# A change to a kernel

A Trainium2 kernel in raw Bass for eight cores. Each change is traced through the code before it is run; then its result is given, and at the end why.

## The inputs

From the reference program:

~~~python
D_MODEL = 2048
BATCH = 8
SEQ = 2048
DEPTH = 1
N_MEM = 256
HEAD_DIM = 128
ROPE_THETA = 500000.0
ROT_DIM = HEAD_DIM // 4
EPS = 1e-6
NEG = -1e30
DSWA_GROUPS = ((128, 1), (512, 4), (2048, 16))
DSWA_HEADS_PER_GROUP = 2
DSWA_HEADS = DSWA_HEADS_PER_GROUP * len(DSWA_GROUPS)
DSWA_WIDTH = DSWA_HEADS * HEAD_DIM
DSWA_OUT = DSWA_HEADS_PER_GROUP * HEAD_DIM
HY_WIDTH = 3 * D_MODEL // 8
HY_ORDER = 2
HY_SHORT = 3
HY_EMB = 33
HY_FILTER_HIDDEN = 64
HY_FAST_DECAY = 0.3
HY_SLOW_DECAY = 1.5
HY_TARGET = 1e-2
MEM_HEADS = 4
MEM_WIDTH = MEM_HEADS * HEAD_DIM
N_BRANCH = 3
D_FF = 256 * ((8 * D_MODEL // 3 + 255) // 256)
IN_WIDTH = 3 * DSWA_WIDTH + (HY_ORDER + 1) * HY_WIDTH + MEM_WIDTH + N_BRANCH * D_MODEL
IN_SPLITS = (DSWA_WIDTH, 2 * DSWA_WIDTH, 3 * DSWA_WIDTH,
             3 * DSWA_WIDTH + (HY_ORDER + 1) * HY_WIDTH,
             3 * DSWA_WIDTH + (HY_ORDER + 1) * HY_WIDTH + MEM_WIDTH)
F32 = jnp.float32
def setup_inputs(seed: int = 0) -> dict:
    key = jax.random.key(seed)
    ks = iter(jax.random.split(key, 48))
    def nrm(shape, scale):
        return scale * jax.random.normal(next(ks), shape, jnp.float32)
    def gain(shape):
        return 1.0 + 0.02 * jax.random.normal(next(ks), shape, jnp.float32)
    Lr = DEPTH
    Hf = HY_FILTER_HIDDEN
    return {
        'x': nrm((BATCH, SEQ, D_MODEL), 1.0),
        'mem': nrm((BATCH, N_MEM, D_MODEL), 1.0),
        'g_ff1': gain((Lr, D_MODEL)),
        'w_ff1_in': nrm((Lr, D_MODEL, 2 * D_FF), D_MODEL ** -0.5),
        'w_ff1_out': nrm((Lr, D_FF, D_MODEL), D_FF ** -0.5),
        'g_mix': gain((Lr, D_MODEL)),
        'w_in': nrm((Lr, D_MODEL, IN_WIDTH), D_MODEL ** -0.5),
        'a_gq': gain((Lr, HEAD_DIM)),
        'a_gk': gain((Lr, HEAD_DIM)),
        'hy_conv_w': nrm((Lr, HY_SHORT, (HY_ORDER + 1) * HY_WIDTH), HY_SHORT ** -0.5),
        'hy_conv_b': nrm((Lr, (HY_ORDER + 1) * HY_WIDTH), 0.02),
        'hy_f_w1': nrm((Lr, HY_EMB, Hf), HY_EMB ** -0.5),
        'hy_f_b1': nrm((Lr, Hf), 0.02),
        'hy_f_w2': nrm((Lr, Hf, Hf), Hf ** -0.5),
        'hy_f_b2': nrm((Lr, Hf), 0.02),
        'hy_f_w3': nrm((Lr, Hf, Hf), Hf ** -0.5),
        'hy_f_b3': nrm((Lr, Hf), 0.02),
        'hy_f_w4': nrm((Lr, Hf, HY_ORDER * 2 * HY_WIDTH), 0.1 * Hf ** -0.5),
        'hy_f_freq': gain((Lr, Hf)),
        'hy_bias': nrm((Lr, HY_ORDER, HY_WIDTH), 0.1),
        'g_mem': gain((Lr, D_MODEL)),
        'w_mem_kv': nrm((Lr, D_MODEL, 2 * MEM_WIDTH), D_MODEL ** -0.5),
        'm_gq': gain((Lr, HEAD_DIM)),
        'm_gk': gain((Lr, HEAD_DIM)),
        'w_br_a': nrm((Lr, DSWA_OUT, D_MODEL), DSWA_OUT ** -0.5),
        'w_br_b': nrm((Lr, HY_WIDTH, D_MODEL), HY_WIDTH ** -0.5),
        'w_br_c': nrm((Lr, MEM_WIDTH, D_MODEL), MEM_WIDTH ** -0.5),
        'w_out': nrm((Lr, D_MODEL, D_MODEL), D_MODEL ** -0.5),
        'g_ff2': gain((Lr, D_MODEL)),
        'w_ff2_in': nrm((Lr, D_MODEL, 2 * D_FF), D_MODEL ** -0.5),
        'w_ff2_out': nrm((Lr, D_FF, D_MODEL), D_FF ** -0.5),
        'g_post': gain((Lr, D_MODEL)),
    }
~~~

## The kernel

This version passes the check below. Parts that the changes do not touch are left out, as marked.

~~~python
import contextlib
import math
import numpy as np
import ml_dtypes
import concourse.bass as bass
import concourse.mybir as mybir
from concourse.bass_utils import run_bass_kernel_spmd
F32 = mybir.dt.float32
BF16 = mybir.dt.bfloat16
AF = mybir.ActivationFunctionType
ALU = mybir.AluOpType
D = 2048
S = 2048
DFF = 5632
NMEM = 256
EPS = 1e-6
INW = 11264
HYW = 768
NFFT = 4096
ENGS = ("pe", "act", "dve", "pool", "sp")
QUEUES = ("sp", "act", "pool")
BYTES = {F32: 4, BF16: 2}
class Res:
    __slots__ = ("lw", "rd", "rdd")
    def __init__(self, inherit=()):
        self.lw = None
        self.rd = {}
        self.rdd = []
        for p in inherit:
            self.note(p)
    def note(self, p):
        if p.dma:
            self.rdd.append(p)
        else:
            k = (p.lane, p.eng)
            q = self.rd.get(k)
            if q is None or q.n < p.n:
                self.rd[k] = p
    def users(self):
        u = list(self.rd.values()) + list(self.rdd)
        if self.lw is not None:
            u.append(self.lw)
        return u
class Op:
    __slots__ = ("eng", "fn", "deps", "dma", "need_inc", "sem", "val", "pre", "n", "lane", "cost", "nbytes", "left", "outs", "fin")
    def __init__(self, eng, lane, fn, dma, n, cost, nbytes):
        self.eng = eng
        self.lane = lane
        self.fn = fn
        self.dma = dma
        self.deps = []
        self.need_inc = False
# ... lines 53 to 61 left out
class Prog:
    def __init__(self, nc, stack, ndma=8):
        self.nc = nc
        self.S = ndma
        self.sem = {e: stack.enter_context(nc.semaphore("c_" + e)) for e in ENGS}
        self.dsem = {q: [stack.enter_context(nc.semaphore("d_%s%d" % (q, i))) for i in range(ndma)] for q in QUEUES}
        self.ops = []
        self.lane = "m"
    def add(self, eng, fn, r=(), w=(), dma=False, cost=100.0, nbytes=0, lane=None):
        op = Op(eng, lane or self.lane, fn, dma, len(self.ops), cost, nbytes)
        cd = {}
        dd = {}
        def dep(p):
            if p is None or p is op:
                return
            if p.dma:
                dd[id(p)] = p
            else:
                k = (p.lane, p.eng)
                q = cd.get(k)
                if q is None or q.n < p.n:
                    cd[k] = p
        for x in r:
            dep(x.lw)
        for x in w:
            dep(x.lw)
            for y in x.rd.values():
                dep(y)
            for y in x.rdd:
                dep(y)
        for x in r:
            x.note(op)
        for x in w:
            x.lw = op
            x.rd = {}
            x.rdd = []
        op.deps = list(cd.values()) + list(dd.values())
        self.ops.append(op)
        return op
    def schedule(self, prio, slack):
# ... lines 102 to 113 left out
        for x in ops:
            if x.left == 0:
                ready[x.n] = 0.0
        bw = {"sp": 200.0, "act": 200.0, "pool": 180.0}
        bwfree = {q: 0.0 for q in QUEUES}
        done = 0
        total = len(ops)
        while done < total:
            pick = None
            for e in heads:
                best = None
                fe = free[e]
                for k, lst in heads[e].items():
                    i = pos[e][k]
                    if i >= len(lst):
                        continue
                    x = lst[i]
                    t = ready.get(x.n)
                    if t is None:
                        continue
                    st = max(t, hold.get(x.n, 0.0), fe)
                    key = (st, prio.get((k, e), prio.get(k, 0)), x.n)
                    if best is None or key < best[0]:
                        best = (key, k, x, t)
                if best is not None and (pick is None or best[0][0] < pick[0][0]):
                    pick = (best[0], e, best[1], best[2], best[3])
            _, e, k, x, t = pick
            st = max(t, free[e])
            pos[e][k] += 1
            order[e].append(x)
            free[e] = st + x.cost
            if x.dma:
                b0 = max(st + x.cost, bwfree[e])
                bwfree[e] = b0 + x.nbytes / bw[e]
                x.fin = bwfree[e] + 3500.0
            else:
                x.fin = free[e] + 190.0
            done += 1
            for y in x.outs:
                y.left -= 1
                if y.left == 0:
                    ready[y.n] = max(p.fin - (190.0 if p.eng == "pe" and y.eng == "pe" else 0.0) for p in y.deps)
                    sl = slack.get((y.lane, y.eng), 0.0)
                    hold[y.n] = max([p.fin + sl * (3.0 if p.dma else 1.0) for p in y.deps if p.eng != y.eng or p.dma], default=0.0)
        self.est = max(free.values())
        return order
    def end(self, prio, slack):
        nc = self.nc
        order = self.schedule(prio, slack)
        for x in self.ops:
            x.deps = [p for p in x.deps if p.dma or x.dma or p.eng != x.eng or p.eng != "pe"]
            for p in x.deps:
                p.need_inc = True
        dcnt = {q: 0 for q in QUEUES}
        for e in ENGS:
            c = 0
            for x in order.get(e, []):
                if x.dma:
                    i = dcnt[e]
                    dcnt[e] += 1
                    x.sem = self.dsem[e][i % self.S]
                    x.val = 16 * (i // self.S + 1)
                    x.pre = (x.sem, 16 * (i // self.S)) if i >= self.S else None
                elif x.need_inc:
                    c += 1
                    x.sem = self.sem[e]
                    x.val = c
        final_dma = []
        for q in QUEUES:
            n = dcnt[q]
            for j in range(min(n, self.S)):
                i = n - 1 - j
                final_dma.append((self.dsem[q][i % self.S], 16 * (i // self.S + 1)))
        def emit(eng_name, e):
            wd = {}
            def wait(sem, val):
                if wd.get(id(sem), 0) >= val:
                    return
                wd[id(sem)] = val
                e.wait_ge(sem, val)
            for x in order.get(eng_name, []):
                need = {}
                for p in x.deps:
                    q = need.get(id(p.sem))
                    if q is None or q[1] < p.val:
                        need[id(p.sem)] = (p.sem, p.val)
                if x.pre is not None:
                    q = need.get(id(x.pre[0]))
                    if q is None or q[1] < x.pre[1]:
                        need[id(x.pre[0])] = x.pre
                for sv in need.values():
                    wait(*sv)
                ins = x.fn(e)
                if x.dma:
                    ins.then_inc(x.sem, 16)
                elif x.need_inc:
                    ins.then_inc(x.sem, 1)
            if eng_name == "sp":
                for sem, val in final_dma:
                    wait(sem, val)
        with nc.Block("main", no_gpsimd_drain=True) as block:
            @block.tensor
            def _(e):
                emit("pe", e)
            @block.scalar
            def _(e):
                emit("act", e)
            @block.vector
            def _(e):
                emit("dve", e)
            @block.gpsimd
            def _(e):
                emit("pool", e)
            @block.sync
            def _(e):
                emit("sp", e)
class Tile:
    __slots__ = ("t", "off", "size", "inherit", "res", "live")
    def __init__(self, t, off, size, inherit):
        self.t = t
        self.off = off
        self.size = size
        self.inherit = inherit
        self.res = {}
        self.live = True
    def R(self, key=0):
        r = self.res.get(key)
        if r is None:
            r = Res(self.inherit)
            self.res[key] = r
        return r
    def __getitem__(self, key):
        return self.t[key]
class Arena:
    def __init__(self, nc, base, limit):
        self.nc = nc
        self.base = base
        self.limit = limit
        self.tiles = []
        self.count = 0
    def at(self, name, off, shape, dt):
        size = BYTES[dt]
        for s_ in shape[1:]:
            size *= s_
        off = int(off)
        assert off % 32 == 0 and off + size <= self.limit, (name, off, size, self.limit)
        inherit = {}
        keep = []
        for t in self.tiles:
            if t.off < off + size and off < t.off + t.size:
                assert not t.live, (name, "over a live tile at", t.off, t.size)
                for r in t.res.values():
                    for p in r.users():
                        inherit[id(p)] = p
                for p in t.inherit:
                    inherit[id(p)] = p
                if t.off < off or t.off + t.size > off + size:
                    keep.append(t)
            else:
                keep.append(t)
        self.tiles = keep
        self.count += 1
        h = self.nc.alloc_sbuf_tensor_at("%s_v%d" % (name, self.count), list(shape), dt, offset=self.base + off)
        t = Tile(h, off, size, list(inherit.values()))
        self.tiles.append(t)
        return t
    def free(self, *ts):
        for t in ts:
            if isinstance(t, (list, tuple)):
                self.free(*t)
            else:
                t.live = False
KB = 1024
NTI = 16
class Ctx:
    pass
def TK(x, tb):
    return [x.R((tb * 4 + i, h)) for i in range(4) for h in range(2)]
def T1(x, t):
    return [x.R((t, h)) for h in range(2)]
def chunked(ap2d):
    return ap2d.rearrange("(k p) n -> p k n", p=128)
class Kern:
    def __init__(self, nc, P, A):
        self.nc = nc
        self.P = P
        self.A = A
        self.lane = "m"
        self.psf = nc.alloc_psum_tensor("psum", [128, 8, 512], F32)
        self.bank_r = [Res() for _ in range(8)]
        self.dram_r = {}
    def bank(self, b):
        return self.psf[:, b, :]
    def bankb(self, b):
        return self.psf[:, b, :].bitcast(BF16)
    def B(self, *bs):
        return [self.bank_r[b] for b in bs]
    def DR(self, *key):
        r = self.dram_r.get(key)
        if r is None:
            r = Res()
            self.dram_r[key] = r
        return r
    def mm(self, out, lhsT, rhs, start, stop, r, w, lane=None):
        n = rhs.free_size()
        c = max(n / 2.4 + 2.1, 110.0) * (4 if rhs.dtype == F32 else 1)
        self.P.add("pe", lambda e: e.matmul(out, lhsT=lhsT, rhs=rhs, start=start, stop=stop), r=r, w=w, cost=c, lane=lane or self.lane)
    def tr(self, out, in_, ident, r, w, lane=None):
        self.P.add("pe", lambda e: e.transpose(out=out, in_=in_, identity=ident), r=r, w=w, cost=116.0, lane=lane or self.lane)
    def act(self, out, in_, func, r, w, scale=None, bias=None, accum=None, lane=None):
        n = out.free_size()
        kw = {}
        c = 190.0 + 0.833 * n
        if scale is not None:
            kw["scale"] = scale
            c += 0.0 if isinstance(scale, float) else 93.0
        if bias is not None:
            kw["bias"] = bias
            c += 93.0
        if accum is not None:
            kw["accum_out"] = accum
            c += 190.0
        self.P.add("act", lambda e: e.activation(out=out, in_=in_, func=func, **kw), r=r, w=w, cost=c, lane=lane or self.lane)
    def acopy(self, out, in_, r, w, lane=None):
        self.P.add("act", lambda e: e.copy(out=out, in_=in_), r=r, w=w, cost=190.0 + 0.833 * out.free_size(), lane=lane or self.lane)
    def tt(self, eng, out, in0, in1, op, r, w, lane=None):
        n = out.free_size()
        c = n * 1.12 + 140 if eng == "dve" else max(n * 2.75 + 150, 560.0)
        self.P.add(eng, lambda e: e.tensor_tensor(out=out, in0=in0, in1=in1, op=op), r=r, w=w, cost=c, lane=lane or self.lane)
    def stt(self, out, in0, scalar, in1, op0, op1, r, w, lane=None):
        self.P.add("dve", lambda e: e.scalar_tensor_tensor(out=out, in0=in0, scalar=scalar, in1=in1, op0=op0, op1=op1), r=r, w=w,
                   cost=out.free_size() * 1.06 + 200, lane=lane or self.lane)
    def ts(self, out, in0, s1, s2, op0, op1, r, w, lane=None):
        n = out.free_size()
        if op1 is None:
            f = lambda e: e.tensor_scalar(out=out, in0=in0, scalar1=s1, scalar2=None, op0=op0)
        else:
            f = lambda e: e.tensor_scalar(out=out, in0=in0, scalar1=s1, scalar2=s2, op0=op0, op1=op1)
        self.P.add("dve", f, r=r, w=w, cost=n * 0.7 + 157, lane=lane or self.lane)
    def vcopy(self, out, in_, r, w, lane=None):
        self.P.add("dve", lambda e: e.tensor_copy(out=out, in_=in_), r=r, w=w, cost=out.free_size() * 1.04 + 157, lane=lane or self.lane)
    def load(self, out, in_, r=(), w=(), q="sp", lane=None):
        nb = out.free_size() * out.shape[0] * (BYTES[out.dtype] if q == "sp" else 4)
        self.P.add(q, lambda e: e.dma_start(out=out, in_=in_), r=r, w=w, dma=True, cost=1170.0 if q == "pool" else 370.0, nbytes=nb,
                   lane=lane or (self.lane + "l"))
    def store(self, out, in_, r=(), w=(), q="sp", lane=None):
        nb = in_.free_size() * 128 * BYTES[in_.dtype]
        self.P.add(q, lambda e: e.dma_start(out=out, in_=in_), r=r, w=w, dma=True, cost=1170.0 if q == "pool" else 370.0, nbytes=nb,
                   lane=lane or (self.lane + "s"))
def norm_rows(K, C, row, row_r, xb, sm, lane=None):
    K.act(xb.t[:], row, AF.Square, r=row_r, w=[xb.R(), sm.R()], accum=sm.t[:, 0:1], lane=lane)
    K.ts(sm.t[:, 1:2], sm.t[:, 0:1], 1.0 / D, EPS, ALU.mult, ALU.add, r=[], w=[sm.R()], lane=lane)
    K.tt("pool", sm.t[:, 2:3], sm.t[:, 1:2], C.mhalf.t[:, 0:1], ALU.pow, r=[C.mhalf.R()], w=[sm.R()], lane=lane)
def norm_scale_T(K, C, row, row_r, gb, xb, sm, dst, dst_r, t, banks, lane=None):
    K.stt(xb.t[:], row, sm.t[:, 2:3], gb.t[:], ALU.mult, ALU.mult, r=list(row_r) + [sm.R(), gb.R()], w=[xb.R()], lane=lane)
    if banks is None:
        for k in range(16):
            o = dst[:, k, t * 128:(t + 1) * 128]
            K.P.add("sp", lambda e, o=o, k=k: e.dma_start(out=o, in_=xb.t[:, k * 128:(k + 1) * 128], transpose=True), r=[xb.R()], w=[dst_r[k // 8]], dma=True,
                    cost=370.0, nbytes=32768, lane="xt")
        return
    for h in range(2):
        b = banks[h]
        pv = K.bankb(b).rearrange("p (k c) -> p k c", c=128)
        for k in range(8):
            K.tr(pv[:, k, :], xb.t[:, (h * 8 + k) * 128:(h * 8 + k + 1) * 128], C.identb.t[:], r=[xb.R(), C.identb.R()], w=K.B(b), lane="x")
        o = dst[:, h * 8:(h + 1) * 8, t * 128:(t + 1) * 128]
        if h == 0:
            K.acopy(o, pv, r=[], w=K.B(b) + [dst_r[0]], lane=lane)
        else:
            K.vcopy(o, pv, r=[], w=K.B(b) + [dst_r[1]], lane=lane)
def load_grow(K, gb, g_row):
    K.load(gb.t[:], g_row, w=[gb.R()])
def stage_norm1(K, C, x, g_row, xnT):
    A = K.A
    xs = [A.at("n_xs", o * KB, [128, D], F32) for o in (80, 88, 96, 164, 172, 180)]
    gb = A.at("n_gb", 104 * KB, [128, D], F32)
    xb = [A.at("n_xb", (112 + 4 * i) * KB, [128, D], BF16) for i in range(4)]
    for t in range(16):
        xr = xs[t % 6]
        K.load(xr.t[:], x[t * 128:(t + 1) * 128, :], w=[xr.R()])
        if t == 0:
            load_grow(K, gb, g_row)
        b = xb[t % 4]
        sm = C.sm[t % 4]
        norm_rows(K, C, xr.t[:], [xr.R()], b, sm)
        norm_scale_T(K, C, xr.t[:], [xr.R()], gb, b, sm, xnT.t, T1(xnT, t), t, (4, 5), lane="x")
    C.first = [xs[1].R()]
    A.free(xs, gb, xb)
PARTS = ((0, 16), (16, 16), (32, 12))
def stage_ffn(K, C, X0, G0, xnT, w_in, w_out, xin, xs, first_src, mid=None, norm=None, final=None):
    A = K.A
    xkey = "xs"
    gTs = {}
    def gt(jl):
        off = G0 + jl * 4 * KB
        return A.at("m_gT", off, [128, S], BF16)
    for jl in range(16):
        gTs[jl] = gt(jl)
    slots = [A.at("m_w", (128 + 16 * i) * KB, [128, 8192], BF16) for i in range(2)]
    sg = [A.at("m_sg", (160 + 2 * i) * KB, [128, 512], F32) for i in range(2)]
    xr4 = [A.at("m_xr", (164 + 2 * i) * KB, [128, 512], F32) for i in range(4)]
    cn = {"slot": 0, "pair": 0, "bank": 0, "xr": 0}
    w2r = None
    for pi, (j0, nj) in enumerate(PARTS):
        last = pi == 2
        if last:
            A.free(xr4, gTs[12], gTs[13], gTs[14], gTs[15])
            if mid is not None:
                mid()
            w2r = [A.at("m_w2r", o, [128, 12, 512], BF16) for o in (G0 + 48 * KB, 164 * KB, 176 * KB, 188 * KB)]
        def load_pair(j, split=False):
            sl = slots[cn["slot"] % 2]
            cn["slot"] += 1
            v = sl.t[:].rearrange("p (k a n) -> p k a n", k=16, a=2)
            if split:
                for jj in range(2):
                    for ab in range(2):
                        c0 = ab * DFF + (j + jj) * 128
                        K.load(v[:, :, ab, jj * 128:(jj + 1) * 128], chunked(w_in[:, c0:c0 + 128]), r=C.first, w=[sl.R((ab, jj))], q="pool")
                return sl, v
            K.load(v[:, :, 0, :], chunked(w_in[:, j * 128:(j + 2) * 128]), w=[sl.R(0), sl.R((0, 0)), sl.R((0, 1))], q="pool")
            K.load(v[:, :, 1, :], chunked(w_in[:, DFF + j * 128:DFF + (j + 2) * 128]), w=[sl.R(1), sl.R((1, 0)), sl.R((1, 1))], q="pool")
            return sl, v
        def unit(sl, v, jj, j, tb, first=False):
            b0 = (cn["pair"] % 2) * 2
            si = sg[cn["pair"] % 2]
            cn["pair"] += 1
            for ab in range(2):
                for k in range(16):
                    K.mm(K.bank(b0 + ab), v[:, k, ab, jj * 128:(jj + 1) * 128], xnT.t[:, k, tb * 512:(tb + 1) * 512], k == 0, k == 15,
                         r=[sl.R((ab, jj)) if first else sl.R(ab)] + TK(xnT, tb), w=K.B(b0 + ab))
            K.act(si.t[:], K.bank(b0), AF.Silu, r=[], w=K.B(b0) + [si.R()])
            g = gTs[j - j0]
            K.tt("dve", g.t[:, tb * 512:(tb + 1) * 512], K.bank(b0 + 1), si.t[:], ALU.mult, r=[si.R()], w=K.B(b0 + 1) + [g.R(tb)])
        j = j0
        if pi == 0:
            ps_ = [load_pair(j, True), load_pair(j + 2)]
            for tb in range(4):
                for q, (sl, v) in enumerate(ps_):
                    for jj in range(2):
                        unit(sl, v, jj, j + q * 2 + jj, tb, q == 0)
            j += 4
        while j < j0 + nj:
            sl, v = load_pair(j)
            for tb in range(4):
                for jj in range(2):
                    unit(sl, v, jj, j + jj, tb)
            j += 2
        if not last:
            for nb in range(4):
                sl = slots[cn["slot"] % 2]
                cn["slot"] += 1
                v = sl.t[:].rearrange("p (k n) -> p k n", k=16)
                K.load(v, chunked(w_out[j0 * 128:(j0 + 16) * 128, nb * 512:(nb + 1) * 512]), w=[sl.R(i) for i in (0, 1, (0, 0), (0, 1), (1, 0), (1, 1))], q="pool")
                for t in range(16):
                    src = first_src if pi == 0 else xs
                    xr = xr4[cn["xr"] % 4]
                    cn["xr"] += 1
                    rr = K.DR(xkey, t, nb)
                    K.load(xr.t[:], src[t * 128:(t + 1) * 128, nb * 512:(nb + 1) * 512], r=[rr], w=[xr.R()])
                    b = cn["bank"] % 4
                    cn["bank"] += 1
                    for k in range(16):
                        K.mm(K.bank(b), gTs[k].t[:, t * 128:(t + 1) * 128], v[:, k, :], k == 0, k == 15, r=[sl.R(0), gTs[k].R(t // 4)], w=K.B(b))
                    K.stt(xr.t[:], K.bank(b), 0.5, xr.t[:], ALU.mult, ALU.add, r=[], w=K.B(b) + [xr.R()])
                    K.store(xs[t * 128:(t + 1) * 128, nb * 512:(nb + 1) * 512], xr.t[:], r=[xr.R()], w=[rr])
        else:
            for nb in range(4):
                K.load(w2r[nb].t[:], chunked(w_out[j0 * 128:(j0 + 12) * 128, nb * 512:(nb + 1) * 512]), w=[w2r[nb].R()], q="pool", lane="ml2")
    A.free(slots, sg, xnT)
    rows = [A.at("m_row", (128 + 8 * i) * KB, [128, D], F32) for i in range(2)]
    gb = A.at("m_gb", 144 * KB, [128, D], F32)
    xb = [A.at("m_xb", o, [128, D], BF16) for o in (160 * KB, G0 + 60 * KB)]
    g_row = norm[0] if norm is not None else final[0]
    load_grow(K, gb, g_row)
    hT = None
    if norm is not None:
        hT = A.at("hT", X0, [128, 16, S], BF16)
    else:
        ot = [A.at("m_ot", X0 + 8 * i * KB, [128, D], F32) for i in range(2)]
    for t in range(16):
        row = rows[t % 2]
        K.load(row.t[:], xs[t * 128:(t + 1) * 128, :], r=[K.DR(xkey, t, nb) for nb in range(4)], w=[row.R()])
        for nb in range(4):
            for k in range(12):
                K.mm(K.bank(nb), gTs[k].t[:, t * 128:(t + 1) * 128], w2r[nb].t[:, k, :], k == 0, k == 11, r=[w2r[nb].R(), gTs[k].R(t // 4)], w=K.B(nb))
            K.stt(row.t[:, nb * 512:(nb + 1) * 512], K.bank(nb), 0.5, row.t[:, nb * 512:(nb + 1) * 512], ALU.mult, ALU.add, r=[], w=K.B(nb) + [row.R()])
        sm = C.sm[t % 4]
        b = xb[t % 2]
        norm_rows(K, C, row.t[:], [row.R()], b, sm, lane="x")
        if norm is not None:
            K.store(xs[t * 128:(t + 1) * 128, :], row.t[:], r=[row.R()], w=[K.DR(xkey, t, nb) for nb in range(4)])
            norm_scale_T(K, C, row.t[:], [row.R()], gb, b, sm, hT.t, T1(hT, t), t, None, lane="x")
        else:
            o = ot[t % 2]
            K.stt(o.t[:], row.t[:], sm.t[:, 2:3], gb.t[:], ALU.mult, ALU.mult, r=[row.R(), sm.R(), gb.R()], w=[o.R()], lane="x")
            K.store(final[1][t * 128:(t + 1) * 128, :], o.t[:], r=[o.R()])
    A.free(rows, gb, xb, w2r, [gTs[i] for i in range(12)])
    return hT
GROUPS = ((1, 2048), (4, 512), (16, 128))
SCALE = 1.0 / math.sqrt(128.0)
def stage_qkvm(K, C, hT, w_in, T, slots):
    A = K.A
    cosT = A.at("w_cos", 80 * KB, [128, S], F32)
    sinT = A.at("w_sin", 88 * KB, [128, S], F32)
    base = 96 * KB
    sq = [A.at("w_sq", base + i * KB, [128, 512], BF16) for i in range(2)]
    qb = [A.at("w_qb", base + (2 + i) * KB, [128, 512], BF16) for i in range(2)]
    qo = [A.at("w_qo", base + (4 + i) * KB, [128, 512], BF16) for i in range(2)]
    rstd = [A.at("w_rstd", base + (6 + 2 * i) * KB, [128, 512], F32) for i in range(2)]
    u1 = [A.at("w_u1", base + (10 + 2 * i) * KB, [128, 512], F32) for i in range(3)]
    u2 = [A.at("w_u2", base + (16 + 2 * i) * KB, [128, 512], F32) for i in range(2)]
    vs = [A.at("w_vs", base + 20 * KB + 512 * i, [128, 256], BF16) for i in range(4)]
    K.load(cosT.t[:], T.cosT, w=[cosT.R()])
    K.load(sinT.t[:], T.sinT, w=[sinT.R()])
    n = 0
    nv = 0
    for pi in (0, 1, 2, 3, 4, 5, 18, 19, 6, 7, 8):
        sl = slots[C.nslot % 3]
        C.nslot += 1
        K.load(sl.t[:], chunked(w_in[:, pi * 256:(pi + 1) * 256]), w=[sl.R()], q="pool")
        if 6 <= pi < 9:
            g = pi - 6
            d, L = GROUPS[g]
            nt = L // 128
            for i in range(16):
                r_, mt = i // nt, i % nt
                st = r_ + d * mt * 128
                b = C.nbank % 3
                C.nbank += 1
                for k in range(16):
                    K.mm(K.bank(b)[:, 0:256], hT.t[:, k, st:st + d * 127 + 1:d], sl.t[:, k, :], k == 0, k == 15,
                         r=[sl.R()] + [x_ for q in range(16) for x_ in T1(hT, q)], w=K.B(b))
                v = vs[nv % 4]
                nv += 1
                K.acopy(v.t[:], K.bank(b)[:, 0:256], r=[], w=K.B(b) + [v.R()])
                K.store(T.va_d[g, i], v.t[:], r=[v.R()], w=[K.DR("va", g, i)])
            continue
        for jj in range(2):
            j = pi * 2 + jj
            for tb in range(4):
# ... lines 556 to 568 left out
                else:
                    K.act(sq[s2].t[:], K.bank(b), AF.Square, r=[], w=K.B(b) + [sq[s2].R()])
                    K.act(u1[s3].t[:], K.bank(b), AF.Copy, r=[C.cols.R()], w=K.B(b) + [u1[s3].R()], scale=T.mq_col)
                K.mm(K.bank(3), C.onesb.t[:], sq[s2].t[:], True, True, r=[sq[s2].R(), C.onesb.R()], w=K.B(3), lane="x")
                K.act(rstd[s2].t[:], K.bank(3), AF.Ln, r=[C.epsc.R()], w=K.B(3) + [rstd[s2].R()], scale=1.0 / 128, bias=C.epsc.t[:, 0:1], lane="x")
                K.act(rstd[s2].t[:], rstd[s2].t[:], AF.Exp, r=[], w=[rstd[s2].R()], scale=-0.5, lane="x")
                if j < 12:
                    K.mm(K.bank(4), C.Rm.t[:], qb[s2].t[:], True, True, r=[qb[s2].R(), C.Rm.R()], w=K.B(4), lane="x")
                    K.tt("dve", u2[s2].t[:], K.bank(4), sinT.t[:, ts_], ALU.mult, r=[sinT.R()], w=K.B(4) + [u2[s2].R()], lane="x")
                    K.tt("dve", u1[s3].t[:], u1[s3].t[:], u2[s2].t[:], ALU.add, r=[u2[s2].R()], w=[u1[s3].R()], lane="x")
# ... lines 579 to 584 left out
def stream_memkv(K, C, mem, g_row, w_kv):
    A = K.A
    K.lane = "b"
    memT = A.at("k_memT", 172 * KB, [128, 16, NMEM], BF16)
    xs = A.at("k_xs", 180 * KB, [128, D], F32)
    gb = A.at("k_gb", 188 * KB, [128, D], F32)
    xb = A.at("k_xb", 196 * KB, [128, D], BF16)
    load_grow(K, gb, g_row)
    for t in range(2):
        K.load(xs.t[:], mem[t * 128:(t + 1) * 128, :], w=[xs.R()])
        sm = C.smb
        norm_rows(K, C, xs.t[:], [xs.R()], xb, sm)
        K.stt(xb.t[:], xs.t[:], sm.t[:, 2:3], gb.t[:], ALU.mult, ALU.mult, r=[xs.R(), sm.R(), gb.R()], w=[xb.R()])
        for h in range(2):
            b = 5
            pv = K.bankb(b).rearrange("p (k c) -> p k c", c=128)
            for k in range(8):
                K.tr(pv[:, k, :], xb.t[:, (h * 8 + k) * 128:(h * 8 + k + 1) * 128], C.identb.t[:], r=[xb.R(), C.identb.R()], w=K.B(b))
            K.acopy(memT.t[:, h * 8:(h + 1) * 8, t * 128:(t + 1) * 128], pv, r=[], w=K.B(b) + [memT.R()])
    A.free(xs, gb, xb)
    wk = A.at("k_wk", 180 * KB, [128, 16, 512], BF16)
    K.load(wk.t[:], chunked(w_kv[:, 0:512]), w=[wk.R()], q="pool")
    sq = A.at("k_sq", 196 * KB, [128, 256], BF16)
    rstd = A.at("k_rstd", 197 * KB, [128, 256], F32)
    for h in range(4):
        for k in range(16):
            K.mm(K.bank(5)[:, 0:256], wk.t[:, k, h * 128:(h + 1) * 128], memT.t[:, k, :], k == 0, k == 15, r=[wk.R(), memT.R()], w=K.B(5))
        K.act(sq.t[:], K.bank(5)[:, 0:256], AF.Square, r=[], w=K.B(5) + [sq.R()])
        K.mm(K.bank(6)[:, 0:256], C.onesb.t[:], sq.t[:], True, True, r=[sq.R(), C.onesb.R()], w=K.B(6))
        K.act(rstd.t[:], K.bank(6)[:, 0:256], AF.Ln, r=[C.epsc.R()], w=K.B(6) + [rstd.R()], scale=1.0 / 128, bias=C.epsc.t[:, 0:1])
        K.act(rstd.t[:], rstd.t[:], AF.Exp, r=[], w=[rstd.R()], scale=-0.5)
        K.stt(C.kmT.t[:, h, :], K.bank(5)[:, 0:256], C.mk_col, rstd.t[:], ALU.mult, ALU.mult, r=[rstd.R(), C.cols.R()], w=K.B(5) + [C.kmT.R()])
    K.load(wk.t[:], chunked(w_kv[:, 512:1024]), w=[wk.R()], q="pool")
    for mt in range(2):
        b = 5 + mt
        for k in range(16):
            K.mm(K.bank(b), memT.t[:, k, mt * 128:(mt + 1) * 128], wk.t[:, k, :], k == 0, k == 15, r=[wk.R(), memT.R()], w=K.B(b))
        K.acopy(C.vm.t[:, mt, :], K.bank(b), r=[], w=K.B(b) + [C.vm.R()])
    A.free(memT, wk, sq, rstd)
    K.lane = "m"
def stage_u(K, C, hT, w_in, T, slots):
    A = K.A
# ... lines 627 to 630 left out
    for i in range(2):
        K.P.add("pool", lambda e, i=i: e.memset(ub[i].t[:], 0.0), w=[ub[i].R()], cost=1900.0, lane="m")
    nu = 0
    ntr = 0
    for cp in range(3):
        for part in range(3):
# ... lines 637 to 640 left out
            for jj in range(2):
# ... lines 642 to 645 left out
                for tb in range(4):
                    b = C.nbank % 3
                    C.nbank += 1
                    for k in range(16):
                        K.mm(K.bank(b), sl.t[:, k, jj * 128:(jj + 1) * 128], hT.t[:, k, tb * 512:(tb + 1) * 512], k == 0, k == 15, r=[sl.R()] + TK(hT, tb), w=K.B(b))
                    K.acopy(u.t[:, :, 1 + tb * 128:1 + (tb + 1) * 128], K.bank(b).rearrange("p (m q) -> p q m", q=4), r=[], w=K.B(b) + [u.R()])
                w0, w1, w2 = (T.cw[:, jh, i:i + 1] for i in range(3))
                rr = [u.R(), C.cols.R()]
# ... lines 654 to 659 left out
                if part == 0:
                    K.acopy(ucb.t[:], c.t[:], r=[c.R()], w=[ucb.R()])
                    o = ut[ntr % 2]
                    ntr += 1
                    for h in range(2):
                        pv = K.bankb(3).rearrange("p (k c) -> p k c", c=128)
                        for k in range(8):
                            q = h * 8 + k
                            K.tr(pv[:, k, :], ucb.t[:, q // 4, (q % 4) * 128:(q % 4 + 1) * 128], C.identb.t[:], r=[ucb.R(), C.identb.R()], w=K.B(3), lane="x")
                        K.acopy(o.t[:, h * 8:(h + 1) * 8, :], pv, r=[], w=K.B(3) + [o.R()], lane="x")
                    K.store(T.utm_d[jh], o.t[:].rearrange("p a c -> p (a c)"), r=[o.R()], w=[K.DR("utm", jh)])
    A.free(ub, uc, ucb, ut)
def stream_attn_a(K, C, T, ym):
    A = K.A
    K.lane = "b"
# ... lines 675 to 678 left out
    E = [A.at("a_E", 141 * KB + i * 512, [128, 256], BF16) for i in range(3)]
# ... lines 680 to 683 left out
    for hh in range(2):
        K.P.add("pool", lambda e: e.memset(acc.t[:].rearrange("p a n -> p (a n)"), 0.0), w=[acc.R()], cost=3600.0, lane="b")
        for g in range(3):
            d, L = GROUPS[g]
# ... lines 688 to 693 left out
            N = len(its)
            LAG = 2
            def geom(it):
                r_, kt = its[it]
                qlo = max(0, 128 * kt - 64)
                qhi = min(L, 128 * kt + 192)
                mo = qlo - (128 * kt - 64)
                ks = slice(r_ + d * 128 * kt, r_ + d * (128 * kt + 127) + 1, d)
                qs = slice(r_ + d * qlo, r_ + d * (qhi - 1) + 1, d)
                return r_ * nt + kt, qhi - qlo, mo, ks, qs
            for it in range(N + LAG):
                if it < N:
                    i, nq, mo, ks, qs = geom(it)
                    b3 = it % 3
                    sb_ = 4 + it % 2
                    K.mm(K.bank(sb_)[:, 0:nq], kT.t[:, ks], qT.t[:, qs], True, True, r=[kT.R(), qT.R()], w=K.B(sb_))
                    K.act(E[b3].t[:, 0:nq], K.bank(sb_)[:, 0:nq], AF.Exp, r=[], w=K.B(sb_) + [E[b3].R()], scale=SCALE)
                    K.tt("pool", Em[b3].t[:, 0:nq], E[b3].t[:, 0:nq], mask.t[:, mo:mo + nq], ALU.mult, r=[E[b3].R(), mask.R()], w=[Em[b3].R()])
                jt = it - LAG
                if jt >= 0:
                    i, nq, mo, ks, qs = geom(jt)
                    b3 = jt % 3
                    ob = 6 + jt % 2
                    K.mm(K.bank(ob)[:, 0:nq], vv.t[:, i, hh * 128:(hh + 1) * 128], Em[b3].t[:, 0:nq], True, True, r=[vv.R(), Em[b3].R()], w=K.B(ob))
                    K.mm(K.bank(ob)[:, 256:256 + nq], C.onesb.t[:], Em[b3].t[:, 0:nq], True, True, r=[Em[b3].R(), C.onesb.R()], w=K.B(ob))
                    K.tt("dve", acc.t[:, :, qs], acc.t[:, :, qs], K.bank(ob).rearrange("p (a n) -> p a n", a=2)[:, :, 0:nq], ALU.add, r=[], w=K.B(ob) + [acc.R()])
        K.act(acc.t[:, 1, :], acc.t[:, 1, :], AF.Ln, r=[], w=[acc.R()])
# ... lines 721 to 723 left out
    K.lane = "m"
def stream_attn_c(K, C, T, ym):
    A = K.A
    K.lane = "b"
    qT = [A.at("c_q", (125 + 4 * i) * KB, [128, S], BF16) for i in range(2)]
    E = [A.at("c_E", (133 + 2 * i) * KB, [128, 2, 512], BF16) for i in range(2)]
    rd = [A.at("c_rd", (137 + 2 * i) * KB, [128, 512], F32) for i in range(2)]
    its = [(h, tb) for h in range(4) for tb in range(4)]
    for it, (h, tb) in enumerate(its):
# ... lines 733 to 737 left out
        for mt in range(2):
            K.mm(K.bank(4 + mt), C.kmT.t[:, h, mt * 128:(mt + 1) * 128], q.t[:, ts_], True, True, r=[C.kmT.R(), q.R()], w=K.B(4 + mt))
            K.act(E[b].t[:, mt, :], K.bank(4 + mt), AF.Exp, r=[], w=K.B(4 + mt) + [E[b].R()], scale=SCALE)
        for mt in range(2):
# ... lines 742 to 749 left out
    K.lane = "m"
MAGIC = 12582912.0
def stream_filter(K, C, T):
    A = K.A
    P = K.P
    K.lane = "b"
# ... lines 756 to 765 left out
    for tb in range(4):
# ... lines 767 to 769 left out
        for li in range(3):
            dst = (h1, h2, None)[li]
            K.mm(K.bank(6)[0:64, :], ws[li].t[0:kk, :], src.t[0:kk, :], True, True, r=[ws[li].R(), src.R()], w=K.B(6))
            K.ts(v.t[:], K.bank(6)[0:64, :], T.f_b[0:64, li:li + 1], T.f_freq[0:64, 0:1], ALU.add, ALU.mult, r=[C.fcols.R()], w=K.B(6) + [v.R()])
            K.ts(tm.t[:], v.t[:], 1.0 / (2 * math.pi), MAGIC, ALU.mult, ALU.add, r=[v.R()], w=[tm.R()])
# ... lines 775 to 790 left out
    for o in range(2):
        for cc in range(6):
# ... lines 793 to 796 left out
            for p in range(4):
                K.load(dec.t[:], T.dec[cc, p], w=[dec.R()])
                for mc in range(4):
                    s0 = 512 * mc + p
                    K.mm(K.bank(6 + mc // 2)[:, (mc % 2) * 256:(mc % 2) * 256 + 256], hh.t[0:64, s0:s0 + 509:4], w.t[:], True, True,
                         r=[hh.R(), w.R()], w=K.B(6 + mc // 2))
                pv = K.psf[:, 6:8, :].rearrange("p b (a d c) -> p (b a) d c", a=2, d=2)
                tav = ta.t[:].rearrange("p (a c) -> p a c", c=128)
                tbv = tb_.t[:].rearrange("p (a c) -> p a c", c=128)
                K.acopy(tav, pv[:, :, 1, :], r=[], w=K.B(6, 7) + [ta.R()])
                for di, op in ((0, ALU.add), (1, ALU.subtract)):
                    K.tt("dve", tbv, pv[:, :, 0, :], tav, op, r=[ta.R()], w=K.B(6, 7) + [tb_.R()])
                    K.tt("dve", kk_.t[:, p * 4:(p + 1) * 4, di * 128:(di + 1) * 128], tbv,
                         dec.t[:].rearrange("p (a c) -> p a c", c=128), ALU.mult, r=[tb_.R(), dec.R()], w=[kk_.R()])
            for fc in range(4):
                for p in (2, 3, 0, 1):
# ... lines 813 to 820 left out
                    for (b, c0, ri, kc, n) in jobs:
                        for mc in range(4):
                            K.mm(K.bank(b)[:, c0:c0 + n], m.t[:, mc, ri, :], kk_.t[:, p * 4 + mc, kc:kc + n], mc == 0, mc == 3,
                                 r=[m.R(), kk_.R()], w=K.B(b))
                v2 = lambda ap: ap.rearrange("p (a c) -> p a c", c=128)
                w1, w3s = v2(K.bank(5)), v2(ta.t[:])
                b0, b2s = v2(K.bank(7)[:, 0:256]), ko.t[:, 0:2, :]
                s02, d02 = v2(tb_.t[:, 0:256]), v2(tb_.t[:, 256:512])
                s13, d13 = v2(dec.t[:, 0:256]), v2(dec.t[:, 256:512])
                K.acopy(ta.t[:], K.bank(6), r=[], w=K.B(6) + [ta.R()])
                K.acopy(b2s, v2(K.bank(7)[:, 256:512]), r=[], w=K.B(7) + [ko.R()])
                K.tt("dve", s02, b0, b2s, ALU.add, r=[ko.R()], w=K.B(7) + [tb_.R()])
                K.tt("dve", d02, b0, b2s, ALU.subtract, r=[ko.R()], w=K.B(7) + [tb_.R()])
# ... lines 834 to 839 left out
    K.lane = "m"
    return [hh, kk_, mats, w4, dec, ta, tb_, ko]
def stream_hyena(K, C, T):
    A = K.A
    K.lane = "b"
# ... lines 845 to 847 left out
    G = A.at("d_g", 126 * KB, [128, 4, 4, 2, 256], BF16)
    cn = {"r": 0, "k": 0}
    def mat(src):
        m = ring[cn["r"] % 6]
        cn["r"] += 1
        K.load(m.t[:], src, w=[m.R()])
        return m
    def swap(ap):
        return ap[:, ::-1, :]
    def forward(g, o, ut):
        t1 = A.at("d_t1", 106 * KB, [128, 8, 256], F32)
        t2 = A.at("d_t2", 114 * KB, [128, 4, 256], F32)
        U = A.at("d_u", 118 * KB, [128, 8, 256], F32)
        for fc in range(4):
# ... lines 862 to 871 left out
            for q in range(2):
                bv = K.bank(4 + q).rearrange("p (a c) -> p a c", c=256)
                cv = t2.t[:, 2 * q:2 * q + 2, :]
                K.acopy(cv, K.bank(6 + q).rearrange("p (a c) -> p a c", c=256), r=[], w=K.B(6 + q) + [t2.R(q)])
                K.tt("dve", sd[:, 2 * q:2 * q + 2, :], bv, cv, ALU.add, r=[t2.R(q)], w=K.B(4 + q) + [t1.R()])
                K.tt("dve", sd[:, 4 + 2 * q:6 + 2 * q, :], bv, cv, ALU.subtract, r=[t2.R(q)], w=K.B(4 + q) + [t1.R()])
# ... lines 878 to 903 left out
    def inverse(g, o, ut, yb):
# ... lines 905 to 907 left out
        for p in range(4):
# ... lines 909 to 919 left out
            for ci in range(2):
# ... lines 921 to 932 left out
                if o == 0:
                    K.acopy(b.t[:], z.t[:], r=[z.R()], w=[b.R()])
                    K.store(T.z1_d[cc, p], z.t[:], r=[z.R()], w=[K.DR("z1", cc, p)])
                    def fin(b=b, p=p, ci=ci, bk=bb + ci):
                        pv = K.bankb(bk)[:, 0:512].rearrange("p (k c) -> p k c", c=128)
                        for mc in range(4):
                            K.tr(pv[:, mc, :], b.t[:, mc * 128:(mc + 1) * 128], C.identb.t[:], r=[b.R(), C.identb.R()], w=K.B(bk))
                        K.acopy(ut.t[:, p * 4:(p + 1) * 4, ci * 128:(ci + 1) * 128], pv, r=[], w=K.B(bk) + [ut.R()])
                    late.append(fin)
                else:
                    K.acopy(yb[ci].t[:, p:p + 2045:4], z.t[:], r=[z.R()], w=[yb[ci].R()])
        for f in late:
            f()
# ... lines 946 to 960 left out
    K.lane = "m"
    return [ring, kt, zr, G]
GATE0 = 5120
def gate_mms(K, hT, sl, jj, tb, b):
    for k in range(16):
        K.mm(K.bank(b), sl.t[:, k, jj * 128:(jj + 1) * 128], hT.t[:, k, tb * 512:(tb + 1) * 512], k == 0, k == 15, r=[sl.R()] + TK(hT, tb), w=K.B(b))
def stage_pass1(K, C, hT, w_in, w_brs, T, slots, ym, bchunks):
    A = K.A
# ... lines 969 to 1021 left out
def stage_merge_b(K, C, hT, mg, w_in, w_brs, T, slots, border):
    A = K.A
# ... lines 1024 to 1057 left out
def stage_out_proj(K, C, mg, w_o, xs, g_row, w0):
    A = K.A
# ... lines 1060 to 1074 left out
    gb = A.at("r_gb", 194 * KB, [128, D], F32)
    xb = [A.at("r_xb", (48 + 4 * i) * KB, [128, D], BF16) for i in range(2)]
    load_grow(K, gb, g_row)
    for t in range(16):
# ... lines 1079 to 1087 left out
        sm = C.sm[t % 4]
        norm_rows(K, C, row.t[:], [row.R()], xb[t % 2], sm, lane="x")
        K.store(xs[t * 128:(t + 1) * 128, :], row.t[:], r=[row.R()], w=dr)
        norm_scale_T(K, C, row.t[:], [row.R()], gb, xb[t % 2], sm, mg.t, T1(mg, t), t, None, lane="x")
    A.free(rows, gb, xb, w1)
NCOL = 88
PRIO = {("x", "pe"): 0, ("m", "pe"): 1, ("b", "pe"): 0.5, "x": 0, "m": 1, "b": 2, "ms": 0, "ml": 1, "ml2": 1, "bs": 2, "bl": 2, "xs": 0, "xl": 0}
SLACK = {("b", "pe"): 900.0, ("x", "pe"): 500.0, ("m", "dve"): 600.0, ("m", "act"): 300.0}
def build_program():
    nc = bass.Bass("TRN2", target_bir_lowering=False)
    T = Ctx()
    C = Ctx()
    def inp(name, shape, dt=F32):
        return nc.dram_tensor(name, list(shape), dt, kind="ExternalInput").ap()
    def scr(name, shape, dt=F32):
        return nc.dram_tensor(name, list(shape), dt).ap()
# ... lines 1104 to 1135 left out
    out = nc.dram_tensor("out", [S, D], F32, kind="ExternalOutput").ap()
# ... lines 1137 to 1147 left out
    with contextlib.ExitStack() as st:
        P = Prog(nc, st)
        off = [16512]
        def per(name, shape, dt):
            size = BYTES[dt]
            for s_ in shape[1:]:
                size *= s_
            h = nc.alloc_sbuf_tensor_at(name, list(shape), dt, offset=off[0])
            t = Tile(h, off[0], size, [])
            off[0] += -(-size // 32) * 32
            return t
# ... lines 1159 to 1169 left out
        A = Arena(nc, off[0], 229344 - off[0])
# ... lines 1171 to 1173 left out
        K = Kern(nc, P, A)
# ... lines 1175 to 1177 left out
        K.load(C.Rm.t[:], Rm_d, w=[C.Rm.R()])
        P.add("dve", lambda e: e.memset(C.onesb.t[:], 1.0), w=[C.onesb.R()])
        P.add("dve", lambda e: e.memset(C.epsc.t[:], EPS), w=[C.epsc.R()])
        P.add("dve", lambda e: e.memset(C.mhalf.t[:], -0.5), w=[C.mhalf.R()])
        P.add("act", lambda e: e.activation(out=C.smb.t[:, 3:4], in_=C.epsc.t[:, 0:1], func=AF.Silu), r=[C.epsc.R()], w=[C.smb.R()], cost=1500.0)
        cols = C.cols.t
        T.gq_col = cols[:, 0:1]
# ... lines 1185 to 1192 left out
        def row(g):
            return g[0:1, :].broadcast_to([128, D])
# ... lines 1195 to 1219 left out
_CONSTS = {}
def host_consts():
# ... lines 1222 to 1260 left out
    M = np.stack([np.cos(th), -np.sin(th)], axis=0).reshape(2, 4, 128, 4, 128, 4)
# ... lines 1262 to 1281 left out
BIG = ("g_ff1", "g_mix", "g_ff2", "g_post", "g_mem", "w_ff1_in", "w_ff1_out", "w_ff2_in", "w_ff2_out", "w_in", "w_mem_kv", "w_br_a", "w_br_b",
       "w_br_c", "w_out", "hy_f_w1", "hy_f_w2", "hy_f_w3", "hy_f_w4")
def make_in_map(inputs, b):
    m = dict(host_consts())
    m.update(layout_small(inputs))
    m["x"] = np.ascontiguousarray(inputs["x"][b])
    m["mem"] = np.ascontiguousarray(inputs["mem"][b])
    for k in BIG:
        v = np.asarray(inputs[k])
        m[k] = np.ascontiguousarray(v[0]) if v.ndim == 3 else np.ascontiguousarray(v)
    return m
def kernel(**inputs):
    inputs = {k: np.asarray(v) for k, v in inputs.items()}
    nc = build_program()
    in_maps = [make_in_map(inputs, b) for b in range(8)]
    res = run_bass_kernel_spmd(nc, in_maps, core_ids=list(range(8)))
    return np.stack([np.asarray(r["out"], dtype=np.float32) for r in res.results], axis=0)
~~~

## The check

Each version is built for the chip and then run in the instruction-level simulator with its race detector on. The run must end, and the outputs must be finite and agree with the reference within bounds. A version can fail by a data race, a semaphore race, a deadlock, NaN or inf, wrong values, a read of memory that it has not written, or a refusal by the build. The simulator fills memory that was never written with NaN and refuses most reads of bytes that still belong to an earlier tile.

## Change 1, to the kernel above

~~~diff
--- before.py
+++ after.py
@@ -290,7 +290,7 @@
 def TK(x, tb):
     return [x.R((tb * 4 + i, h)) for i in range(4) for h in range(2)]
 def T1(x, t):
-    return [x.R((t, h)) for h in range(2)]
+    return [x.R((t, k)) for k in range(16)]
 def chunked(ap2d):
     return ap2d.rearrange("(k p) n -> p k n", p=128)
 class Kern:
@@ -369,7 +369,7 @@
     if banks is None:
         for k in range(16):
             o = dst[:, k, t * 128:(t + 1) * 128]
-            K.P.add("sp", lambda e, o=o, k=k: e.dma_start(out=o, in_=xb.t[:, k * 128:(k + 1) * 128], transpose=True), r=[xb.R()], w=[dst_r[k // 8]], dma=True,
+            K.P.add("sp", lambda e, o=o, k=k: e.dma_start(out=o, in_=xb.t[:, k * 128:(k + 1) * 128], transpose=True), r=[xb.R()], w=[dst_r[k]], dma=True,
                     cost=370.0, nbytes=32768, lane="xt")
         return
     for h in range(2):
@@ -379,9 +379,9 @@
             K.tr(pv[:, k, :], xb.t[:, (h * 8 + k) * 128:(h * 8 + k + 1) * 128], C.identb.t[:], r=[xb.R(), C.identb.R()], w=K.B(b), lane="x")
         o = dst[:, h * 8:(h + 1) * 8, t * 128:(t + 1) * 128]
         if h == 0:
-            K.acopy(o, pv, r=[], w=K.B(b) + [dst_r[0]], lane=lane)
+            K.acopy(o, pv, r=[], w=K.B(b) + dst_r[:8], lane=lane)
         else:
-            K.vcopy(o, pv, r=[], w=K.B(b) + [dst_r[1]], lane=lane)
+            K.vcopy(o, pv, r=[], w=K.B(b) + dst_r[8:], lane=lane)
 def load_grow(K, gb, g_row):
     K.load(gb.t[:], g_row, w=[gb.R()])
 def stage_norm1(K, C, x, g_row, xnT):
~~~

### Trace

1. The diff in order.
 - `T1(x, t)` now returns sixteen resources `(t, 0)`..`(t, 15)` instead of two. `TK`, just above it, is unchanged.
 - In the `banks is None` branch, the SP transpose for column block `k` writes `dst_r[k]` instead of `dst_r[k // 8]`.
 - In the PE-transpose branch, the ScalarE copy (bank 4, blocks 0..7) writes `dst_r[:8]`, and the VectorE copy (bank 5, blocks 8..15) writes `dst_r[8:]`.
 - No buffer, bank, shape or semaphore count is altered. Only dependency keys move.

2. Are the new indices legal? The printed callers pass `T1(xnT, t)`, `T1(hT, t)` and `T1(mg, t)`, each sixteen long, so `dst_r[15]` exists. `w=K.B(b) + dst_r[:8]` joins two lists. `R(key)` creates any key on demand. Nothing is refused here.

3. Keys written, tile by tile.
 - `stage_norm1`, t=0: `acopy` holds `(0,0)`..`(0,7)`, `vcopy` holds `(0,8)`..`(0,15)`. t=7 and t=15 follow the same pattern.
 - `stage_ffn` with `norm`, t=15: sixteen DMAs, block k holding only `(15,k)`.
 - `stage_out_proj` does the same on `mg`.

4. Keys read. `TK` is `[x.R((tb * 4 + i, h)) for i in range(4) for h in range(2)]`.
 - tb=0 gives `(0..3, 0)` and `(0..3, 1)`; tb=3 gives `(12..15, 0)` and `(12..15, 1)`.
 - Before the change, h=1 meant blocks 8..15. Now key 1 is only block 1, or one of the eight keys of the ScalarE copy.
 - The readers in `unit` still loop `for k in range(16)` over `xnT.t[:, k, ...]`, so they read every block.

5. Question: in the first FFN, is the VectorE copy still ordered before `unit`? The lookup yields `lw` of keys 0 and 1, both the `acopy`. No direct edge leads to `vcopy`. An indirect one may exist: the next tile's bank 5 transposes write `K.B(5)` and so wait for the previous `vcopy`, and PE order carries that on if those transposes are placed earlier. For tb=0 this needs t=4's bank 5 transposes ahead of the first unit. The scheduling loop orders by estimated start, so the position is not fixed by the printed dependencies. This race is possible, not certain.

6. Question: does the DMA-transposed tensor have an indirect edge? Take `hT` from `stage_ffn`, t=15. Sixteen transposes go on SP, with eight rotating semaphores. If k=0 is DMA n on slot s with value v, k=8 is DMA n+8 on the same slot with value v+16, and its `pre` waits only for k=0. A reader with `TK(hT, 3)` gets waits for k=0 and k=1 of t=12..15. Reaching v proves nothing about k=8. Blocks 2..7 sit on six other slots, for which these keys produce no wait at the t=15 values.

7. Could SP issue order close it? The Trainium skill's DMA page states that DMAs through the same engine or queue are not ordered and that the completion semaphore is the ordering an author has. So completion of k=1 does not imply completion of k=2..15.

8. Could buffer reuse close it? `xb[t % 2]` makes the `stt` of t=2 wait for all sixteen transposes of t=0, and so on; t=13's are covered when t=15 rewrites `xb[1]`. Nothing in the loop rewrites `xb` after t=14 and t=15. Those tiles lack that closure. Later tiles placed over the freed `xb` may inherit the DMAs, depending on addresses in `build_program`, which is left out.

9. Are there printed readers of such data? `stage_u` multiplies all sixteen k of `hT` with `r=[sl.R()] + TK(hT, tb)`; `gate_mms` does too. The V panels in `stage_qkvm` use `T1(hT, q)` for all sixteen q, so that reader waits fully, and PE work issued after it is covered. The Q/K panels run before it (`0, 1, 2, 3, 4, 5, 18, 19`), but their reader lines are left out. `stage_out_proj` transposes into `mg`; the second `stage_ffn` call is left out, though its `unit` is the only printed FFN reader and uses `TK(xnT, tb)`. Its tb=3 units would read blocks 2..15 of t=14 and t=15 with waits for blocks 0 and 1 alone. The weight loads are on the pool queue and add no edge from those SP transposes.

10. Other effects. Arena inheritance walks all `t.res.values()`, so last writers under keys 2..15 remain. But readers through `TK` are noted only on keys 0 and 1, so an overwrite of blocks 2..15 through `T1` also loses its wait on those readers. Dependencies were only removed or split and still point backward, so no cycle arises. The DMA semaphore assignment and `pre` waits stay as they were.

11. Weighing: the writer side was split into sixteen keys while `TK` still names two. PE reads of blocks 8..15 against the VectorE copy, and of blocks 2..15 against SP transposes, lose their waits. Data may well land in time, but the detector needs an ordering. The forecast is a data race on the normalized transposed activations.

Verdict before the run: it fails with a data race (chance of passing: 4 in 100).

### Result

The version failed with a data race.

~~~text
RaceCondition: Single-core race (core 0)
READ(hT_v73_129) without proper synchronization with prior op WRITE(hT_v73_129) that updates d_sp4 to 1712, but this READ only waited on d_sp4 >= 1696. The prior op is SDMA packets on HWDGE queue of SP (qSPDynamicHW) engines 0,1,2,3,4,5,6,7,8,9,10,11,12,13,14,15 (#852 on engine 0).
Prior Instruction I-47725 :  SP DmaTransposeAnt out=[dt.bfloat16@hT_v73_129_set+6016:[[32768, 128], [1, 128]]] in=[dt.bfloat16@m_xb_v72_128_set+256:[[2048, 128], [1, 128]]] tile_src_rows=16 tile_src_cols=128  update:S[d_sp4]+=16
Current Instruction I-11913 :  PE Matmult out=[dt.float32@psum_set:[[4096, 128], [1, 512]]] in=[dt.bfloat16@hT_v73_129_set+5632:[[32768, 128], [1, 512]], dt.bfloat16@w_sl_v74_130_set+512:[[4096, 128], [1, 128]]] start_tensor_calc=False stop_tensor_calc=False tile_size=(128, 128) tile_position=(0, 0) 
~~~

## Trying a fix

Step 6 found this fault. The write at hT+6016 is block 2, t=15; the read at +5632 is block 2, tb=3. Its d_sp4 wait stops at 1696, short of 1712, because `TK` names only keys 0 and 1. `TK` must name all sixteen, which also mends its other readers.

~~~diff
--- before.py
+++ after.py
@@ -289,5 +289,5 @@
     pass
 def TK(x, tb):
-    return [x.R((tb * 4 + i, h)) for i in range(4) for h in range(2)]
+    return [x.R((tb * 4 + i, k)) for i in range(4) for k in range(16)]
 def T1(x, t):
     return [x.R((t, k)) for k in range(16)]
~~~

Each `TK` reader now depends on every transpose or copy of its four row tiles, and is noted on all sixteen keys, so later overwrites wait for it. Edges still point backward and no buffer grows, so neither a cycle nor a space refusal should arise. The main risk is a left-out line that still names keys 0 and 1 directly for `hT`, `mg` or `xnT`; a changed schedule is a smaller one. A pass is likely. Chance of passing: 88 in 100.

The patched version passed the check.

The run confirms that naming all sixteen keys in `TK` ends the reported race and leaves nothing else that the check finds; the patched version was not run on a chip. The patch cures the fault and keeps the whole change, so each transpose still has its own key. Each matmul reads one block of `k` and declares all sixteen, but its accumulation group reads them all, so the group waits for no block that it does not read. The reported read takes its other operand from a `w_sl` tile and may be in the left-out Q/K lines of `stage_qkvm`; that it goes through `TK` is inferred from the pass, since the patch changes `TK` alone. The printed lines show no other place to mend.

## Why change 1 failed

The deciding rule is from the code: apart from the `pre` wait on a reused slot, an operation gets a wait for another's completion only through a `Res`, shared or inherited. Before the change, `dst_r[k // 8]` chained the transposes of each half write after write, so waiting for the last writers, k=7 and k=15, covered all sixteen. Without that chain a chip could read stale activations too (not run).

The trace in hindsight. Steps 4, 6 and 7 decided it, and step 8 names the two row tiles that buffer reuse leaves open.

Step 5 is wrong in "For tb=0 this needs t=4's bank 5 transposes ahead of the first unit". If that call of `stage_ffn` follows `stage_norm1`, as step 5 takes it, the split weight loads read `C.first`, whose last writer is the `xs[1]` load of t=13. That load waits for the `stt` of t=7, which follows the `vcopy` of t=0..6 in VectorE's lane `x`. So the first units have those copies ordered through their weights, and the question stays open only for later row tiles.

Step 10 is too broad in "blocks 2..15": the ScalarE copy writes keys 0..7 together, so for blocks 2..7 there it keeps the readers' wait through keys 0 and 1. Its last sentence, that the DMA semaphore assignment and `pre` waits stay as they were, is unsupported: `end` assigns slots and values by position in the scheduled order, and the removed write-after-write chain changes the ready times from which `schedule` builds that order.

Step 6's slot arithmetic assumes sixteen consecutive SP DMAs, a guess. Step 9 on the second FFN rests on left-out calls.

The VectorE-copy race of step 5 was not reported; the patched version's `TK` names keys 8..15 and lacks it.

To carry over. When a dependency key is split more finely on the writer side, list every helper that builds reader keys and check that it names every new key whose data its readers read. Check also whether the coarse key had chained the writes, since waiting for one of several DMAs then may no longer cover the others.
